# A change to a kernel

A Trainium2 kernel in Tile. Each change is traced through the code before it is run; then its result is given, and at the end why.

## The inputs

From the reference program:

~~~python
D_MODEL = 2048
BATCH = 1
SEQ = 256
DEPTH = 1
PE_DIM = 256
MIX_WIDTH = D_MODEL
ML_WIDTH = MIX_WIDTH // 2
ML_HEADS = 4
ML_DV = ML_WIDTH // ML_HEADS
ML_DQK = ML_DV // 2
ML_QK = ML_HEADS * ML_DQK
ML_CONV = 4
ML_CHUNK = 64
HG_WIDTH = MIX_WIDTH - ML_WIDTH
HG_EXPAND = 128
HG_HEADS = HG_WIDTH // HG_EXPAND
HG_DV = HG_WIDTH // HG_HEADS
HG_FDIM = HG_HEADS * HG_EXPAND
HG_CHUNK = 64
EPS = 1e-6
SPLIT_SIZES = (ML_QK, ML_QK, ML_WIDTH, ML_WIDTH, ML_WIDTH, ML_HEADS, ML_HEADS,
               HG_FDIM, HG_FDIM, HG_WIDTH, HG_WIDTH)
IN_COLS = sum(SPLIT_SIZES)
PLE_DIM = 256
CHUNK = 128
SGU_GROUPS = 8
SGU_GROUP_DIM = 128
SGU_WIDTH = SGU_GROUPS * SGU_GROUP_DIM
SB_HEADS = 8
SB_HEAD_DIM = 128
SB_WIDTH = SB_HEADS * SB_HEAD_DIM
Q_BLOCK = 128
FFN_HIDDEN = ((8 * D_MODEL + 3 * 256 - 1) // (3 * 256)) * 256
IN_COLS_2 = 2 * SGU_WIDTH + 3 * SB_WIDTH + 2 * D_MODEL
_drawn_inputs = setup_inputs
def setup_inputs(seed=0):
    out = dict(first_inputs(seed))
    for name, value in second_inputs(seed + 1).items():
        if name != "x":
            out[name + "_2"] = value
    return out
def setup_inputs(seed=0):
    import zlib
    import numpy as np
    out = dict(_drawn_inputs(seed))
    spreads = {}
    factors = {'conv_b': 8.0,
     'ml_b_i': 64.0,
     'ml_norm_w': 5.791,
     'hg_norm_w': 3.029,
     'pe_norm_w': 6.096,
     'sgu_norm_g_2': 5.029,
     'q_norm_g_2': 8.0,
     'k_norm_g_2': 8.0,
     'ple_norm_g_2': 25.233,
     'b_s_2': 2.701}
    for name, (base, spread) in spreads.items():
        noise = np.random.default_rng([zlib.crc32(name.encode()), seed]).standard_normal(out[name].shape)
        drawn = base * np.exp(spread * noise) if base else spread * noise
        out[name] = __import__('jax').numpy.asarray(drawn.astype(out[name].dtype))
    for name, factor in factors.items():
        out[name] = (out[name] * factor).astype(out[name].dtype)
    return out
~~~

## The kernel

This version passes the check below. Parts that the changes do not touch are left out, as marked.

~~~python
from contextlib import ExitStack
import numpy as np
import concourse.bacc as _bacc
import concourse.bass as bass
import concourse.tile as _tile
from concourse import mybir
from concourse.bass_utils import run_bass_kernel_spmd
F32 = mybir.dt.float32
F32R = mybir.dt.float32r
U8 = mybir.dt.uint8
AF = mybir.ActivationFunctionType
ALU = mybir.AluOpType
AX = mybir.AxisListType
D = 2048
S = 256
KD = D // 128
EPS = 1e-6
FFN = 5632
NBLK = FFN // 512
SLOT = 1036
QSCALE = 128.0 ** -0.5
CST = {}
_o = 0
for _n, _w in (
    ("norm", 16), ("fin", 16), ("attn", 16), ("pe", 16), ("ffn", 16), ("ple", 16),
    ("mln", 8), ("hgn", 8), ("cw", 32), ("cb", 8), ("lb", 16), ("qg", 1), ("kg", 1), ("sg", 8),
):
    CST[_n] = (_o, _w)
    _o += _w
NCST = _o
def emit(tc, a, stages="ABCDEFGH", dbg=None):
    nc = tc.nc
    ctx = ExitStack()
    with ctx:
        _emit(tc, nc, ctx, a, stages, dbg or (lambda name, ap: None))
def _emit(tc, nc, ctx, a, stages, dbg):
    PE, ACT, DVE, POOL = nc.tensor, nc.scalar, nc.vector, nc.gpsimd
    const = ctx.enter_context(tc.tile_pool(name="const", bufs=1))
    wraw = ctx.enter_context(tc.tile_pool(name="wraw", bufs=3))
    wsp = ctx.enter_context(tc.tile_pool(name="wsp", bufs=3))
    slots = ctx.enter_context(tc.tile_pool(name="slots", bufs=24))
    bigs = ctx.enter_context(tc.tile_pool(name="bigs", bufs=4))
    tiny = ctx.enter_context(tc.tile_pool(name="tiny", bufs=4))
    psm = ctx.enter_context(tc.tile_pool(name="psm", bufs=4, space=bass.MemoryType.PSUM))
    psa = ctx.enter_context(tc.tile_pool(name="psa", bufs=4, space=bass.MemoryType.PSUM))
    cnt = [0]
    def nm(s):
        cnt[0] += 1
        return f"{s}{cnt[0]}"
    def slot(shape, dt=F32):
        return slots.tile([128] + list(shape), dt, tag="slot", name=nm("slot"))
    def big(shape, dt=F32):
        return bigs.tile([128] + list(shape), dt, tag="big", name=nm("big"))
    def small(n, p=128, tag="t32"):
        return tiny.tile([p, n], F32, tag=tag, name=nm("tiny"))
    def mmps():
        return psm.tile([128, 512], F32, tag="mm", name=nm("mm"))
    def aux(shape=(512,), p=128):
        return psa.tile([p] + list(shape), F32, tag="aux", name=nm("aux"))
    def bc(ap, n, axis):
        ap = ap.unsqueeze(axis)
        shape = list(ap.shape)
        shape[axis] = n
        return ap.to_broadcast(shape)
    def split_chunk(raw, n, ncols, k0, first):
        hi = wsp.tile([128, n, ncols], F32R, tag="hi", name=nm("hi"))
        lo = wsp.tile([128, n, ncols], F32R, tag="lo", name=nm("lo"))
        ACT.copy(hi, raw[:, k0:k0 + n])
        DVE.tensor_tensor(lo, raw[:, k0:k0 + n], hi.bitcast(F32), op=ALU.subtract)
        return hi, lo
    def units_of(w, g, ncols, nk, fine=False):
        nu = nk // 4 if nk >= 4 else 1
        per = min(nk, 4)
        for u in (range(nu) if not isinstance(g, tuple) else g[1]):
            gi = g if not isinstance(g, tuple) else g[0]
            with tc.high_priority():
                raw = wraw.tile([128, per, ncols], F32, tag="raw", name=nm("raw"))
                src = w[gi, u].rearrange("p (k n) -> p k n", n=ncols)
                if fine and u == 0:
                    for k in range(per):
                        nc.sync.dma_start(out=raw[:, k], in_=src[:, k])
                else:
                    nc.sync.dma_start(out=raw, in_=src)
            step = 1 if (fine and u == 0) else 2
            for k0 in range(0, per, step):
                with tc.high_priority():
                    hi, lo = split_chunk(raw, step, ncols, k0, False)
                for k in range(step):
                    yield u * 4 + k0 + k, hi[:, k], lo[:, k]
    class Act:
        def __init__(self, nk):
            self.hi = [None] * (nk // 4 if nk >= 4 else 1)
            self.lo = [None] * len(self.hi)
        def get(self, k):
            return self.hi[k // 4][:, k % 4], self.lo[k // 4][:, k % 4]
        def new(self, c, n=4):
            self.hi[c] = slot([n, 256], F32R)
            self.lo[c] = slot([n, 256], F32R)
            return self.hi[c], self.lo[c]
    def group(w, g, act, nk, ncols=512, T=False, fine=False, base=0):
        ps = [mmps(), mmps()]
        us = list(g[1]) if isinstance(g, tuple) else None
        n = 0
        total = nk if us is None else len(us) * 4
        for k, wh, wl in units_of(w, g, ncols, nk, fine):
            xh, xl = act.get(k - base)
            s, e = n == 0, n == total - 1
            n += 1
            if T:
                for c in range(ncols // 128):
                    o = ps[c // 2][:, (c % 2) * 256:(c % 2) * 256 + 256]
                    cs = slice(c * 128, c * 128 + 128)
                    st = s and c % 2 == 0
                    PE.matmul(o, lhsT=wh[:, cs], rhs=xh, start=st, stop=False)
                    PE.matmul(o, lhsT=wh[:, cs], rhs=xl, start=False, stop=False)
                    PE.matmul(o, lhsT=wl[:, cs], rhs=xh, start=False, stop=e and c % 2 == 1)
            else:
                for t in range(2):
                    ts = slice(t * 128, t * 128 + 128)
                    o = ps[t][:, 0:ncols]
                    PE.matmul(o, lhsT=xh[:, ts], rhs=wh, start=s, stop=False)
                    PE.matmul(o, lhsT=xh[:, ts], rhs=wl, start=False, stop=False)
                    PE.matmul(o, lhsT=xl[:, ts], rhs=wh, start=False, stop=e)
        return ps
    act = {}
    xT = Act(16)
    cst = const.tile([128, NCST], F32, name="cst")
    nc.gpsimd.dma_start(out=cst, in_=a["cst"])
    def cc(n, i=0, w=1):
        return cst[:, CST[n][0] + i:CST[n][0] + i + w]
    def load_act(act, c, src, n, gain=None):
        raw = slot([n, 256])
        nc.sync.dma_start(out=raw, in_=src.rearrange("p (k t) -> p k t", t=256))
        hi, lo = act.new(c, n)
        if gain is None:
            ACT.copy(hi, raw)
            DVE.tensor_tensor(lo, raw, hi.bitcast(F32), op=ALU.subtract)
        else:
            for k in range(n):
                gk = cc(gain, c * 4 + k)
                ACT.activation(hi[:, k], raw[:, k], AF.Copy, scale=gk)
                DVE.scalar_tensor_tensor(lo[:, k], raw[:, k], gk, hi[:, k].bitcast(F32),
                                         op0=ALU.mult, op1=ALU.subtract)
    res = [const.tile([128, D], F32, name=f"res{t}") for t in range(2)]
    with tc.high_priority():
        load_act(xT, 0, a["xT"][0], 4, "norm")
    ones = const.tile([128, 128], F32, name="ones")
    POOL.memset(ones, 1.0)
    ident = const.tile([128, 128], F32, name="ident")
    POOL.affine_select(out=ident, in_=ones, pattern=[[-1, 128]], compare_op=ALU.is_equal,
                       fill=0.0, base=0, channel_multiplier=1)
    upper = const.tile([128, 128], F32, name="upper")
    POOL.affine_select(out=upper, in_=ones, pattern=[[1, 128]], compare_op=ALU.is_ge,
                       fill=0.0, base=0, channel_multiplier=-1)
    strict = const.tile([128, 128], F32, name="strict")
    POOL.affine_select(out=strict, in_=ones, pattern=[[1, 128]], compare_op=ALU.is_ge,
                       fill=0.0, base=-1, channel_multiplier=-1)
    nones = const.tile([128, 128], F32, name="nones")
    POOL.memset(nones, -1.0)
    nlower = const.tile([128, 128], F32, name="nlower")
    POOL.affine_select(out=nlower, in_=nones, pattern=[[-1, 128]], compare_op=ALU.is_ge,
                       fill=0.0, base=-1, channel_multiplier=1)
    nhalf = const.tile([128, 1], F32, name="nhalf")
    POOL.memset(nhalf, -0.5)
    negsel = const.tile([4, 4, 128], F32, name="negsel")
    POOL.affine_select(out=negsel, in_=bc(nones[0:4], 4, 1), pattern=[[-1, 4], [0, 128]],
                       compare_op=ALU.is_equal, fill=0.0, base=0, channel_multiplier=1)
    LV = (1, 2, 4, 8, 16, 32, 64)
    bmask = const.tile([128, len(LV), 64], U8, name="bmask")
    for i, h in enumerate(LV):
        nb = 64 // h
        m = tiny.tile([128, 64], F32, tag="m64", name=nm("m64"), bufs=2)
        m3 = m.rearrange("p (b i) -> p b i", i=h)
        POOL.affine_select(out=m3, in_=ones[:, 0:64].rearrange("p (b i) -> p b i", i=h),
                           pattern=[[-2 * h, nb], [0, h]], compare_op=ALU.is_ge,
                           fill=0.0, base=0, channel_multiplier=1)
        POOL.affine_select(out=m3, in_=m3, pattern=[[2 * h, nb], [0, h]], compare_op=ALU.is_ge,
                           fill=0.0, base=h - 1, channel_multiplier=-1)
        POOL.tensor_copy(bmask[:, i], m)
    rmask = const.tile([128, 4, 64], F32, name="rmask")
    POOL.memset(rmask, 1.0)
    POOL.memset(rmask[:, :, 0:1], 0.0)
    ifb = const.tile([128, 8], F32, name="ifb")
    nc.gpsimd.dma_start(out=ifb, in_=a["ifb"].to_broadcast([128, 8]))
    def rsqrt_mean(out, ss, n):
        ms = small(out.shape[-1])
        ms = ms[:, 0:out.shape[-1]]
        DVE.tensor_scalar(ms, ss, 1.0 / n, EPS, op0=ALU.mult, op1=ALU.add)
        POOL.tensor_tensor(out, ms, nhalf.to_broadcast(list(out.shape)), op=ALU.pow)
    def row_stats(parts):
        ss = small(2)
        DVE.tensor_reduce(ss, parts, axis=AX.X, op=ALU.add)
        r = const.tile([128, 2], F32, name=nm("rstd"))
        rsqrt_mean(r, ss, D)
        return r
    def bcast_row(r):
        dg = tiny.tile([128, 2, 128], F32, tag="dg", name=nm("dg"), bufs=1)
        for t in range(2):
            DVE.tensor_scalar(dg[:, t], ident, r[:, t:t + 1], None, op0=ALU.mult)
        p = aux()
        PE.matmul(p[:, 0:256], lhsT=ones, rhs=dg.rearrange("p a b -> p (a b)"), start=True, stop=True)
        rb = const.tile([128, 256], F32, name=nm("rb"))
        DVE.tensor_copy(rb, p[:, 0:256])
        return rb
    def new_parts():
        return const.tile([128, 2, 4], F32, name=nm("parts"))
    def square_sum(out, src):
        junk = tiny.tile([128, 512], F32, tag="junk", name=nm("junk"), bufs=2)
        ACT.activation(junk, src, AF.Square, accum_out=out)
    def transpose_split(act, c, srcs, gain=None, gi=0, n=4):
        hi, lo = act.new(c, n)
        for k0 in range(0, n, 2):
            p = aux([2, 256])
            for k in range(2):
                for t in range(2):
                    PE.transpose(p[:, k, t * 128:t * 128 + 128],
                                 srcs[t][:, (k0 + k) * 128:(k0 + k) * 128 + 128], ident)
            if gain is None:
                ACT.copy(hi[:, k0:k0 + 2], p)
                DVE.tensor_tensor(lo[:, k0:k0 + 2], p, hi[:, k0:k0 + 2].bitcast(F32), op=ALU.subtract)
            else:
                for k in range(2):
                    gk = cc(gain, gi + k0 + k)
                    ACT.activation(hi[:, k0 + k], p[:, k], AF.Copy, scale=gk)
                    DVE.scalar_tensor_tensor(lo[:, k0 + k], p[:, k], gk, hi[:, k0 + k].bitcast(F32),
                                             op0=ALU.mult, op1=ALU.subtract)
    def head_rstd(src, nh, dh):
        sq = tiny.tile([128, nh, dh], F32, tag="junk", name=nm("sq"), bufs=2)
        ACT.activation(sq, src, AF.Square)
        ss = small(nh, tag="hss")
        DVE.tensor_reduce(ss, sq, axis=AX.X, op=ALU.add)
        r = small(nh, tag="hrs")
        rsqrt_mean(r, ss, dh)
        return r
    wA, wV = a["w_a"], a["w_v"]
    ps = group(wA, 0, xT, 16, T=True, fine=True) if False else None
    first = True
    def a_rest():
        with tc.high_priority():
            for c in range(1, 4):
                load_act(xT, c, a["xT"][c], 4, "norm")
        for t in range(2):
            nc.gpsimd.dma_start(out=res[t], in_=a["x"][t * 128:t * 128 + 128, :])
    a_rest()
    pp = new_parts()
    for t in range(2):
        for n in range(4):
            square_sum(pp[:, t, n:n + 1], res[t][:, n * 512:n * 512 + 512])
    rs1 = row_stats(pp)
    rb1 = bcast_row(rs1)
    rb1b = bc(rb1, 2, 1)
    lbt = const.tile([128, 8], F32, name="lbt")
    oml = const.tile([128, 8], F32, name="oml")
    l0, l1 = cc("lb", 0, 8), cc("lb", 8, 8)
    lmx = small(8)
    DVE.tensor_tensor(lmx, l0, l1, op=ALU.max)
    le = small(16, tag="t16")
    DVE.tensor_tensor(le[:, 0:8], l0, lmx, op=ALU.subtract)
# ... lines 259 to 265 left out
    DVE.tensor_scalar(oml, lbt, -1.0, 1.0, op0=ALU.mult, op1=ALU.add)
    def evac_T(ps, dst, rb):
        for j in range(2):
            DVE.tensor_tensor(dst[:, 2 * j:2 * j + 2], ps[j].rearrange("p (a b) -> p a b", a=2), rb, op=ALU.mult)
    ft, qt = [], []
    for gi in range(2):
        ps = group(wA, gi, xT, 16, T=True, fine=(gi == 0))
        f = slot([4, 256])
        evac_T(ps, f, rb1b)
        ft.append(f)
    for gi in range(2):
        ps = group(wA, 2 + gi, xT, 16, T=True)
        f = slot([4, 256])
        evac_T(ps, f, rb1b)
        qt.append(f)
    dbg("ft0", ft[0]); dbg("qt0", qt[0])
    AT = []
    def hgrn_scores(hf):
# ... lines 284 to 297 left out
        for t in range(2):
            p = aux([4, 128])
            for h in range(4):
                ts = slice(t * 128, t * 128 + 128)
                PE.matmul(p[:, h], lhsT=kk[:, h, ts], rhs=q[:, h, ts], start=True, stop=True)
            DVE.tensor_tensor(at[:, t], p, bc(ident, 4, 1), op=ALU.mult)
        for i, hl in enumerate(LV):
            nb = 1024 // (2 * hl)
            X = slot([4, 256])
            def v(ap):
                return ap.rearrange("p a b -> p (a b)").rearrange("p (n two h) -> p n two h", two=2, h=hl)
            Xv, cv, kv, qv = v(X), v(c), v(kk), v(q)
            last = cv[:, :, 0, hl - 1:hl]
            if hl < 64:
                xf = X.rearrange("p a b -> p (a b)").rearrange("p (n w) -> p n w", w=2 * hl)
                cf = c.rearrange("p a b -> p (a b)").rearrange("p (n w) -> p n w", w=2 * hl)
                DVE.tensor_tensor(xf, cf, last.to_broadcast([128, nb, 2 * hl]), op=ALU.subtract)
                ACT.activation(Xv[:, :, 1], Xv[:, :, 1], AF.Exp)
            else:
                DVE.tensor_tensor(Xv[:, :, 0], cv[:, :, 0], last.to_broadcast([128, nb, hl]), op=ALU.subtract)
                ACT.activation(Xv[:, :, 1], cv[:, :, 1], AF.Exp)
            ACT.activation(Xv[:, :, 0], Xv[:, :, 0], AF.Exp, scale=-1.0)
# ... lines 320 to 325 left out
                    PE.matmul(p[:, t, h], lhsT=xs,
                              rhs=xs.rearrange("p (n two h) -> p n two h", two=2, h=hl)[:, :, 1],
                              start=True, stop=True)
            dst = at[:, 0:2].rearrange("p t a (n two h) -> p (t a) n two h", two=2, h=hl)[:, :, :, 1]
            DVE.copy_predicated(dst, bc(bmask[:, i].rearrange("p (n h) -> p n h", h=hl), 8, 1),
                                p.rearrange("p t a (n h) -> p (t a) n h", h=hl))
        X = slot([4, 256])
        adj = small(16, tag="adj")
        adv = adj.rearrange("p (a b) -> p a b", b=4)
        cend = c.rearrange("p a (n w) -> p a n w", w=64)[:, :, :, 63]
        DVE.tensor_tensor(adv[:, :, 0], cend[:, :, 0], cend[:, :, 1], op=ALU.add)
        DVE.tensor_copy(adv[:, :, 1], cend[:, :, 1])
        DVE.memset(adv[:, :, 2], 0.0)
        DVE.tensor_copy(adv[:, :, 3], cend[:, :, 2])
        X4 = X.rearrange("p a (n w) -> p a n w", w=64)
        c4 = c.rearrange("p a (n w) -> p a n w", w=64)
        DVE.tensor_tensor(X4[:, :, 0:2], c4[:, :, 0:2], bc(adv[:, :, 0:2], 64, 3), op=ALU.subtract)
        DVE.tensor_tensor(X4[:, :, 2:4], c4[:, :, 2:4], bc(adv[:, :, 2:4], 64, 3), op=ALU.add)
        ACT.activation(X[:, :, 0:128], X[:, :, 0:128], AF.Exp, scale=-1.0)
        ACT.activation(X[:, :, 128:256], X[:, :, 128:256], AF.Exp)
# ... lines 346 to 356 left out
    for gi in range(2):
        ps = group(wA, 4 + gi, xT, 16)
# ... lines 359 to 361 left out
    def hgrn_out(hf):
        at = AT[hf]
        for t in range(2):
            p = aux([4, 128])
            for h in range(4):
                vs = slice((4 * hf + h) * 128, (4 * hf + h) * 128 + 128)
                if t == 0:
                    PE.matmul(p[:, h], lhsT=at[:, 0, h], rhs=i_nat[0][:, vs], start=True, stop=True)
                else:
                    PE.matmul(p[:, h], lhsT=at[:, 2, h], rhs=i_nat[0][:, vs], start=True, stop=False)
                    PE.matmul(p[:, h], lhsT=at[:, 1, h], rhs=i_nat[1][:, vs], start=False, stop=True)
            y = yb[t][:, hf * 512:hf * 512 + 512].rearrange("p (a b) -> p a b", b=128)
            ACT.copy(y, p)
            r = head_rstd(y, 4, 128)
            DVE.tensor_tensor(y, y, bc(r, 128, 2), op=ALU.mult)
    for hf in range(2):
        hgrn_out(hf)
    dbg("yb0", yb[0]); dbg("yb1", yb[1])
    qk = []
    for gi in range(2):
        ps = group(wA, 6 + gi, xT, 16, T=True)
        raw = slot([4, 259])
        POOL.memset(raw[:, :, 0:3], 0.0)
        evac_T(ps, raw[:, :, 3:259], rb1b)
        acc = slot([4, 256])
        for h in range(4):
            ch = gi * 4 + h
            DVE.tensor_scalar(acc[:, h], raw[:, h, 0:256], cc("cw", ch), None, op0=ALU.mult)
            for j in range(1, 4):
                DVE.scalar_tensor_tensor(acc[:, h], raw[:, h, j:j + 256], cc("cw", 8 * j + ch), acc[:, h],
                                         op0=ALU.mult, op1=ALU.add)
        for h in range(4):
# ... lines 394 to 398 left out
    ifp = const.tile([128, 2, 8], F32, name="ifp")
    for t in range(2):
        POOL.memset(vml[t][:, :, 256:257], 1.0)
    for gi in range(3):
        ps = group(wV, gi, xT, 16, ncols=344)
# ... lines 404 to 414 left out
    def mlstm():
        fp = ifp[:, :, 4:8]
        lf = const.tile([128, 2, 4], F32, name="lf")
        t1 = const.tile([128, 2, 4], F32, name="lft")
# ... lines 419 to 423 left out
        PE.matmul(p[:, 0], lhsT=upper, rhs=lf[:, 0], start=True, stop=True)
        PE.matmul(p[:, 1], lhsT=ones, rhs=lf[:, 0], start=True, stop=False)
        PE.matmul(p[:, 1], lhsT=upper, rhs=lf[:, 1], start=False, stop=True)
        B = const.tile([128, 2, 4], F32, name="Bc")
        DVE.tensor_copy(B, p)
        cj = const.tile([128, 2, 4], F32, name="cj")
        DVE.tensor_tensor(cj, ifp[:, :, 0:4], B, op=ALU.subtract)
        p2 = aux([256], p=4)
        for t in range(2):
            PE.transpose(p2[:, t * 128:t * 128 + 128], cj[:, t], ident)
        cT = tiny.tile([4, 256], F32, tag="cT", name="cT", bufs=1)
        DVE.tensor_copy(cT, p2)
        MT = tiny.tile([4, 256], F32, tag="MT", name="MT", bufs=1)
        DVE.tensor_tensor_scan(MT, cT, cT, initial=0.0, op0=ALU.max, op1=ALU.max)
        p3 = aux([2, 4])
        for t in range(2):
            PE.transpose(p3[:, t], MT[:, t * 128:t * 128 + 128], ident[0:4, 0:4])
        em = const.tile([128, 2, 4], F32, name="em")
        DVE.tensor_tensor(em, p3, B, op=ALU.add)
        ACT.activation(em, em, AF.Exp, scale=-1.0)
        W = big([4, 384])
        for h in range(4):
            p = aux([512])
            PE.matmul(p[:, 0:256], lhsT=negsel[:, h], rhs=MT, start=True, stop=True)
            DVE.tensor_scalar(W[:, h, 0:256], p[:, 0:256], cj[:, 0, h:h + 1], 0.0, op0=ALU.add, op1=ALU.min)
            DVE.tensor_scalar(W[:, h, 256:384], p[:, 128:256], cj[:, 1, h:h + 1], 0.0, op0=ALU.add, op1=ALU.min)
# ... lines 450 to 459 left out
        for t in range(2):
            for h in range(4):
# ... lines 462 to 468 left out
                ACT.activation(dn, p[:, 256:257], AF.Abs)
                DVE.tensor_tensor(dn, dn, em[:, t, h:h + 1], op=ALU.max)
                rc = small(1, tag="rc")
                DVE.reciprocal(rc, dn)
                ACT.activation(ha[t][:, h], p[:, 0:256], AF.Copy, scale=rc)
            for h2 in range(2):
                y = ha[t][:, 2 * h2:2 * h2 + 2]
                r = head_rstd(y, 2, 256)
                DVE.tensor_tensor(y, y, bc(r, 256, 2), op=ALU.mult)
    mlstm()
    dbg("ha0", ha[0]); dbg("ha1", ha[1])
    yT = Act(16)
    for gi in range(2):
        ps = group(wA, 8 + gi, xT, 16)
        sg = slot([2, 512])
        for t in range(2):
            ACT.activation(sg[:, t], ps[t], AF.Silu, scale=rs1[:, t:t + 1])
            y = yb[t][:, gi * 512:gi * 512 + 512]
            DVE.tensor_tensor(y, y, sg[:, t], op=ALU.mult)
        transpose_split(yT, 2 + gi, [yb[t][:, gi * 512:gi * 512 + 512] for t in range(2)], "hgn", gi * 4)
    for gi in range(2):
        ps = group(wA, 10 + 2 * gi, xT, 16)
        so = slot([2, 512])
        hv = [ha[t].rearrange("p a b -> p (a b)")[:, gi * 512:gi * 512 + 512] for t in range(2)]
        for t in range(2):
            ACT.activation(so[:, t], ps[t], AF.Sigmoid, scale=rs1[:, t:t + 1])
            DVE.tensor_tensor(hv[t], hv[t], so[:, t], op=ALU.mult)
        ps = group(wA, 11 + 2 * gi, xT, 16)
        sz = slot([2, 512])
        for t in range(2):
            ACT.activation(sz[:, t], ps[t], AF.Silu, scale=rs1[:, t:t + 1])
            DVE.tensor_tensor(hv[t], hv[t], sz[:, t], op=ALU.mult)
        transpose_split(yT, gi, hv, "mln", gi * 4)
    dbg("ya0", ha[0]); dbg("yb0g", yb[0])
    if "B" not in stages:
        return
    pp = new_parts()
    hT = Act(16)
    for n in range(4):
        ps = group(a["w_out"], (n, (2, 3, 0, 1)), yT, 16)
        for t in range(2):
            r = res[t][:, n * 512:n * 512 + 512]
            DVE.tensor_tensor(r, r, ps[t], op=ALU.add)
            square_sum(pp[:, t, n:n + 1], r)
        transpose_split(hT, n, [res[t][:, n * 512:n * 512 + 512] for t in range(2)], "pe", n * 4)
    rsC = row_stats(pp)
    dbg("h1", res[0])
    if "C" not in stages:
        return
    pT = Act(2)
    load_act(pT, 0, a["pT"], 2)
    pp, pp2 = new_parts(), new_parts()
    x2T = Act(16)
    for n in range(4):
        ps = group(a["w_pe"], n, pT, 2)
        e = slot([2, 512])
        for t in range(2):
            ACT.copy(e[:, t], ps[t])
        ps = group(a["w_pg"], n, hT, 16)
        fw = tiny.tile([128, 512], F32, tag="fw", name=nm("fw"), bufs=1)
        nc.gpsimd.dma_start(out=fw, in_=a["fin"][:, n * 512:n * 512 + 512].to_broadcast([128, 512]))
        g = slot([2, 512])
        for t in range(2):
            r = res[t][:, n * 512:n * 512 + 512]
            ACT.activation(g[:, t], ps[t], AF.Sigmoid, scale=rsC[:, t:t + 1])
            DVE.tensor_tensor(g[:, t], g[:, t], e[:, t], op=ALU.mult)
            DVE.tensor_tensor(r, r, g[:, t], op=ALU.add)
            square_sum(pp[:, t, n:n + 1], r)
            DVE.tensor_tensor(r, r, fw, op=ALU.mult)
            square_sum(pp2[:, t, n:n + 1], r)
        transpose_split(x2T, n, [res[t][:, n * 512:n * 512 + 512] for t in range(2)], "attn", n * 4)
    rsF = row_stats(pp)
    ss2 = small(2)
# ... lines 542 to 544 left out
    rs2 = const.tile([128, 2], F32, name="rs2")
    rsqrt_mean(rs2, ss2, D)
    rsD = const.tile([128, 2], F32, name="rsD")
# ... lines 548 to 550 left out
    for t in range(2):
        DVE.tensor_scalar(res[t], res[t], rsF[:, t:t + 1], None, op0=ALU.mult)
    dbg("x2", res[0])
    if "D" not in stages:
        return
    wD = a["w_d"]
    qkT = {}
    for wi, (name, gain) in enumerate((("q", "qg"), ("k", "kg"))):
        gcol = cc(gain)
        if name == "q":
            gq = const.tile([128, 1], F32, name="gq")
            DVE.tensor_scalar(gq, gcol, QSCALE, None, op0=ALU.mult)
            gcol = gq
        for gi in range(2):
            ps = group(wD, 2 * wi + gi, x2T, 16)
            q = slot([2, 4, 128])
            for t in range(2):
                ACT.activation(q[:, t].rearrange("p a b -> p (a b)"), ps[t], AF.Copy, scale=rsD[:, t:t + 1])
                r = head_rstd(q[:, t], 4, 128)
                DVE.tensor_tensor(q[:, t], q[:, t], bc(r, 128, 2), op=ALU.mult)
            o = slot([4, 256])
            for h0 in (0, 2):
# ... lines 573 to 579 left out
    for gi in range(2):
        ps = group(wD, 4 + gi, x2T, 16)
# ... lines 582 to 585 left out
    def stick(b):
        q, k = qkT["q", b], qkT["k", b]
        Z, E, N = big([4, 384]), big([4, 384]), big([4, 384])
# ... lines 589 to 609 left out
        hi, lo = ybT.new(b)
        for h0 in (0, 2):
            p = aux([2, 256])
            for h in range(2):
                vs = slice((4 * b + h0 + h) * 128, (4 * b + h0 + h) * 128 + 128)
                PE.matmul(p[:, h], lhsT=vatt[0][:, vs], rhs=E[:, h0 + h, 0:256], start=True, stop=False)
                PE.matmul(p[:, h, 128:256], lhsT=vatt[1][:, vs], rhs=E[:, h0 + h, 256:384], start=False, stop=True)
            ACT.copy(hi[:, h0:h0 + 2], p)
            DVE.tensor_tensor(lo[:, h0:h0 + 2], p, hi[:, h0:h0 + 2].bitcast(F32), op=ALU.subtract)
# ... lines 619 to 621 left out
    wsT = slot([8, 128])
    nc.gpsimd.dma_start(out=wsT, in_=a["wsT"].rearrange("p (g t) -> p g t", t=128))
    DVE.tensor_tensor(wsT, wsT, bc(upper, 8, 1), op=ALU.mult)
    bsr = slot([8, 128])
    nc.gpsimd.dma_start(out=bsr.rearrange("p a b -> p (a b)"), in_=a["bs"].to_broadcast([128, 1024]))
    mixT = []
    for gi in range(2):
        ps = group(wD, 6 + gi, x2T, 16)
        v = slot([2, 4, 128])
        for t in range(2):
            ACT.activation(v[:, t].rearrange("p a b -> p (a b)"), ps[t], AF.Gelu_apprx_tanh, scale=rsD[:, t:t + 1])
            r = head_rstd(v[:, t], 4, 128)
            DVE.tensor_tensor(v[:, t], v[:, t], bc(r, 128, 2), op=ALU.mult)
        m = slot([4, 256])
        for g0 in (0, 2):
# ... lines 637 to 641 left out
            for g in range(2):
                gg = 4 * gi + g0 + g
                DVE.scalar_tensor_tensor(m[:, g0 + g].rearrange("p (c t) -> p c t", c=2),
                                         p[:, g].rearrange("p (c t) -> p c t", c=2), cc("sg", gg),
                                         bc(bsr[:, gg], 2, 1), op0=ALU.mult, op1=ALU.add)
        mixT.append(m)
    yaT = Act(8)
    for gi in range(2):
        ps = group(wD, 8 + gi, x2T, 16, T=True)
        u = slot([4, 256])
        evac_T(ps, u, rbDb)
        ACT.activation(u, u, AF.Gelu_apprx_tanh)
        DVE.tensor_tensor(u, u, mixT[gi], op=ALU.mult)
        hi, lo = yaT.new(gi)
        ACT.copy(hi, u)
        DVE.tensor_tensor(lo, u, hi.bitcast(F32), op=ALU.subtract)
    dbg("yaT", yaT.hi[0].bitcast(F32))
    if "E" not in stages:
        return
    mT = Act(16)
    for n in range(4):
        sig = []
        for j in range(2):
            ps = group(wD, 10 + 4 * j + n, x2T, 16)
            s = slot([2, 512])
            for t in range(2):
                ACT.activation(s[:, t], ps[t], AF.Sigmoid, scale=rsD[:, t:t + 1])
            sig.append(s)
        ps = group(a["w_ua"], n, yaT, 8)
        for t in range(2):
            DVE.tensor_tensor(sig[0][:, t], ps[t], sig[0][:, t], op=ALU.mult)
        ps = group(a["w_ub"], n, ybT, 8)
        for t in range(2):
            DVE.tensor_tensor(sig[1][:, t], ps[t], sig[1][:, t], op=ALU.mult)
            DVE.tensor_tensor(sig[0][:, t], sig[0][:, t], sig[1][:, t], op=ALU.add)
        transpose_split(mT, n, [sig[0][:, t] for t in range(2)])
    if "F" not in stages:
        return
    pp = new_parts()
    h3T = Act(16)
    for n in range(4):
        ps = group(a["w_o"], n, mT, 16)
        for t in range(2):
            r = res[t][:, n * 512:n * 512 + 512]
            DVE.tensor_tensor(r, r, ps[t], op=ALU.add)
            square_sum(pp[:, t, n:n + 1], r)
        transpose_split(h3T, n, [res[t][:, n * 512:n * 512 + 512] for t in range(2)], "ffn", n * 4)
    rsG = row_stats(pp)
    rbG = bcast_row(rsG)
    rbGb = bc(rbG, 2, 1)
    dbg("x3", res[0])
    if "G" not in stages:
        return
    pp = new_parts()
    h4T = Act(16)
    for lo_b, hi_b in ((0, 6), (6, NBLK)):
        hid = Act(4 * (hi_b - lo_b))
        for b in range(lo_b, hi_b):
            ps = group(a["w_fg"], b, h3T, 16, T=True)
            s = slot([4, 256])
            evac_T(ps, s, rbGb)
            ACT.activation(s, s, AF.Silu)
            DVE.tensor_tensor(s, s, bc(rbG, 4, 1), op=ALU.mult)
            ps = group(a["w_fu"], b, h3T, 16, T=True)
            for j in range(2):
                sj = s[:, 2 * j:2 * j + 2]
                DVE.tensor_tensor(sj, ps[j].rearrange("p (a b) -> p a b", a=2), sj, op=ALU.mult)
            hi, lo = hid.new(b - lo_b)
            ACT.copy(hi, s)
            DVE.tensor_tensor(lo, s, hi.bitcast(F32), op=ALU.subtract)
        last = hi_b == NBLK
        for n in range(4):
            ps = group(a["w_fo"], (n, tuple(range(lo_b, hi_b))), hid, 44, base=4 * lo_b)
            for t in range(2):
                r = res[t][:, n * 512:n * 512 + 512]
                DVE.tensor_tensor(r, r, ps[t], op=ALU.add)
                if last:
                    square_sum(pp[:, t, n:n + 1], r)
            if last:
                transpose_split(h4T, n, [res[t][:, n * 512:n * 512 + 512] for t in range(2)], "ple", n * 4)
    rsH = row_stats(pp)
    dbg("x4", res[0])
    if "H" not in stages:
        return
    p2T = Act(2)
    load_act(p2T, 0, a["p2T"], 2)
    for n in range(4):
        ps = group(a["w_pl"], n, p2T, 2)
        e = slot([2, 512])
        for t in range(2):
            ACT.copy(e[:, t], ps[t])
        ps = group(a["w_plg"], n, h4T, 16)
        g = slot([2, 512])
        for t in range(2):
            r = res[t][:, n * 512:n * 512 + 512]
            ACT.activation(g[:, t], ps[t], AF.Sigmoid, scale=rsH[:, t:t + 1])
            DVE.tensor_tensor(g[:, t], g[:, t], e[:, t], op=ALU.mult)
            DVE.tensor_tensor(g[:, t], r, g[:, t], op=ALU.add)
            nc.sync.dma_start(out=a["out"][t * 128:t * 128 + 128, n * 512:n * 512 + 512], in_=g[:, t])
def _pack(w, cols):
    k = w.shape[0]
    nk = k // 128
    per = min(nk, 4)
    out = []
    for c0, c1 in cols:
        b = w[:, c0:c1].reshape(nk // per, per, 128, c1 - c0).transpose(0, 2, 1, 3)
        out.append(b.reshape(nk // per, 128, per * (c1 - c0)))
    return np.ascontiguousarray(np.stack(out))
def _pack_t(x):
    nk = x.shape[1] // 128
    per = min(nk, 4)
    b = x.T.reshape(nk // per, per, 128, x.shape[0]).transpose(0, 2, 1, 3)
    return np.ascontiguousarray(b.reshape(nk // per, 128, per * x.shape[0]))
def _c512(starts):
    return [(s, s + 512) for s in starts]
# ... lines 757 to 767 left out
    hq, hf, hi, hg = 4104, 5128, 6152, 7176
# ... lines 769 to 790 left out
    def col(v):
        return v.reshape(-1, 128).T
# ... lines 793 to 800 left out
def build(arrays, stages="ABCDEFGH", dbg=None):
    nc = _bacc.Bacc("TRN2", target_bir_lowering=False, num_devices=1)
    a = {}
    for n, v in arrays.items():
        a[n] = nc.dram_tensor(n, v.shape, mybir.dt.from_np(v.dtype), kind="ExternalInput").ap()
    a["out"] = nc.dram_tensor("out", (S, D), F32, kind="ExternalOutput").ap()
    with _tile.TileContext(nc) as tc:
        emit(tc, a, stages, dbg(nc) if dbg else None)
    return nc
def kernel(**inputs):
    arrays = layout(inputs)
    nc = build(arrays)
    if not nc.is_finalized():
        nc.finalize()
    r = run_bass_kernel_spmd(nc, [arrays], core_ids=[0])
    return np.asarray(r.results[0]["out"]).reshape(1, S, D)
~~~

## The check

Each version is built for the chip and then run in the instruction-level simulator with its race detector on. The run must end, and the outputs must be finite and agree with the reference within bounds. A version can fail by a data race, a semaphore race, a deadlock, NaN or inf, wrong values, a read of memory that it has not written, or a refusal by the build. The simulator fills memory that was never written with NaN and refuses most reads of bytes that still belong to an earlier tile. Tile gives a tile its slot at its first write; tiles of one tag take their slots in the order in which the code first writes them, while other ready work may be reordered; a deadlock over slots is found when the kernel is built. The race detector takes semaphore waits and drains, with what follows from them, as order. Queue order serves between TensorE's matmuls and transposes, except in the row-tile case below; on another engine it does not order a compute instruction's write after an earlier compute instruction's read, whatever the distance. It also counts as data races, when nothing orders them, two engines on one PSUM bank and 32-partition quadrant, reads included; two matmuls from different row tiles of one tiling mode into one bank and quadrant; and two Pool instructions in which different Q7 cores both read or both write the same 16 partitions, the cores being counted from each operand's start partition. A wait on an engine's compute instruction covers its earlier compute instructions. Most reads of SBUF or PSUM bytes last written under another tensor's name are refused, padding included.

## Change 1, to the kernel above

~~~diff
--- before.py
+++ after.py
@@ -38,7 +38,8 @@
     const = ctx.enter_context(tc.tile_pool(name="const", bufs=1))
     wraw = ctx.enter_context(tc.tile_pool(name="wraw", bufs=3))
     wsp = ctx.enter_context(tc.tile_pool(name="wsp", bufs=3))
-    slots = ctx.enter_context(tc.tile_pool(name="slots", bufs=24))
+    slots = ctx.enter_context(tc.tile_pool(name="slots", bufs=22))
+    tmps = ctx.enter_context(tc.tile_pool(name="tmps", bufs=3))
     bigs = ctx.enter_context(tc.tile_pool(name="bigs", bufs=4))
     tiny = ctx.enter_context(tc.tile_pool(name="tiny", bufs=4))
     psm = ctx.enter_context(tc.tile_pool(name="psm", bufs=4, space=bass.MemoryType.PSUM))
@@ -49,6 +50,8 @@
         return f"{s}{cnt[0]}"
     def slot(shape, dt=F32):
         return slots.tile([128] + list(shape), dt, tag="slot", name=nm("slot"))
+    def tmp(shape, dt=F32):
+        return tmps.tile([128] + list(shape), dt, tag="tmp", name=nm("tmp"))
     def big(shape, dt=F32):
         return bigs.tile([128] + list(shape), dt, tag="big", name=nm("big"))
     def small(n, p=128, tag="t32"):
@@ -68,7 +71,7 @@
         ACT.copy(hi, raw[:, k0:k0 + n])
         DVE.tensor_tensor(lo, raw[:, k0:k0 + n], hi.bitcast(F32), op=ALU.subtract)
         return hi, lo
-    def units_of(w, g, ncols, nk, fine=False):
+    def units_of(w, g, ncols, nk, fine=False, hook=None):
         nu = nk // 4 if nk >= 4 else 1
         per = min(nk, 4)
         for u in (range(nu) if not isinstance(g, tuple) else g[1]):
@@ -81,6 +84,8 @@
                         nc.sync.dma_start(out=raw[:, k], in_=src[:, k])
                 else:
                     nc.sync.dma_start(out=raw, in_=src)
+            if hook is not None:
+                hook(u + 1)
             step = 1 if (fine and u == 0) else 2
             for k0 in range(0, per, step):
                 with tc.high_priority():
@@ -89,7 +94,7 @@
                     yield u * 4 + k0 + k, hi[:, k], lo[:, k]
     class Act:
         def __init__(self, nk):
-            self.hi = [None] * (nk // 4 if nk >= 4 else 1)
+            self.hi = [None] * max(nk // 4, 1)
             self.lo = [None] * len(self.hi)
         def get(self, k):
             return self.hi[k // 4][:, k % 4], self.lo[k // 4][:, k % 4]
@@ -97,12 +102,12 @@
             self.hi[c] = slot([n, 256], F32R)
             self.lo[c] = slot([n, 256], F32R)
             return self.hi[c], self.lo[c]
-    def group(w, g, act, nk, ncols=512, T=False, fine=False, base=0):
+    def group(w, g, act, nk, ncols=512, T=False, fine=False, base=0, hook=None):
         ps = [mmps(), mmps()]
         us = list(g[1]) if isinstance(g, tuple) else None
         n = 0
         total = nk if us is None else len(us) * 4
-        for k, wh, wl in units_of(w, g, ncols, nk, fine):
+        for k, wh, wl in units_of(w, g, ncols, nk, fine, hook):
             xh, xl = act.get(k - base)
             s, e = n == 0, n == total - 1
             n += 1
@@ -129,7 +134,7 @@
     def cc(n, i=0, w=1):
         return cst[:, CST[n][0] + i:CST[n][0] + i + w]
     def load_act(act, c, src, n, gain=None):
-        raw = slot([n, 256])
+        raw = tmp([n, 256])
         nc.sync.dma_start(out=raw, in_=src.rearrange("p (k t) -> p k t", t=256))
         hi, lo = act.new(c, n)
         if gain is None:
@@ -233,14 +238,14 @@
         rsqrt_mean(r, ss, dh)
         return r
     wA, wV = a["w_a"], a["w_v"]
-    ps = group(wA, 0, xT, 16, T=True, fine=True) if False else None
-    first = True
     def a_rest():
-        with tc.high_priority():
-            for c in range(1, 4):
+        for t in range(2):
+            nc.sync.dma_start(out=res[t], in_=a["x"][t * 128:t * 128 + 128, :])
+    def load_x_chunk(c):
+        if c < 4:
+            with tc.high_priority():
                 load_act(xT, c, a["xT"][c], 4, "norm")
-        for t in range(2):
-            nc.gpsimd.dma_start(out=res[t], in_=a["x"][t * 128:t * 128 + 128, :])
+    ps0 = group(wA, 0, xT, 16, T=True, fine=True, hook=load_x_chunk)
     a_rest()
     pp = new_parts()
     for t in range(2):
@@ -269,7 +274,7 @@
             DVE.tensor_tensor(dst[:, 2 * j:2 * j + 2], ps[j].rearrange("p (a b) -> p a b", a=2), rb, op=ALU.mult)
     ft, qt = [], []
     for gi in range(2):
-        ps = group(wA, gi, xT, 16, T=True, fine=(gi == 0))
+        ps = ps0 if gi == 0 else group(wA, gi, xT, 16, T=True)
         f = slot([4, 256])
         evac_T(ps, f, rb1b)
         ft.append(f)
@@ -303,7 +308,7 @@
             DVE.tensor_tensor(at[:, t], p, bc(ident, 4, 1), op=ALU.mult)
         for i, hl in enumerate(LV):
             nb = 1024 // (2 * hl)
-            X = slot([4, 256])
+            X = tmp([4, 256])
             def v(ap):
                 return ap.rearrange("p a b -> p (a b)").rearrange("p (n two h) -> p n two h", two=2, h=hl)
             Xv, cv, kv, qv = v(X), v(c), v(kk), v(q)
@@ -329,7 +334,7 @@
             dst = at[:, 0:2].rearrange("p t a (n two h) -> p (t a) n two h", two=2, h=hl)[:, :, :, 1]
             DVE.copy_predicated(dst, bc(bmask[:, i].rearrange("p (n h) -> p n h", h=hl), 8, 1),
                                 p.rearrange("p t a (n h) -> p (t a) n h", h=hl))
-        X = slot([4, 256])
+        X = tmp([4, 256])
         adj = small(16, tag="adj")
         adv = adj.rearrange("p (a b) -> p a b", b=4)
         cend = c.rearrange("p a (n w) -> p a n w", w=64)[:, :, :, 63]
@@ -380,7 +385,7 @@
     qk = []
     for gi in range(2):
         ps = group(wA, 6 + gi, xT, 16, T=True)
-        raw = slot([4, 259])
+        raw = tmp([4, 259])
         POOL.memset(raw[:, :, 0:3], 0.0)
         evac_T(ps, raw[:, :, 3:259], rb1b)
         acc = slot([4, 256])
@@ -480,7 +485,7 @@
     yT = Act(16)
     for gi in range(2):
         ps = group(wA, 8 + gi, xT, 16)
-        sg = slot([2, 512])
+        sg = tmp([2, 512])
         for t in range(2):
             ACT.activation(sg[:, t], ps[t], AF.Silu, scale=rs1[:, t:t + 1])
             y = yb[t][:, gi * 512:gi * 512 + 512]
@@ -488,13 +493,13 @@
         transpose_split(yT, 2 + gi, [yb[t][:, gi * 512:gi * 512 + 512] for t in range(2)], "hgn", gi * 4)
     for gi in range(2):
         ps = group(wA, 10 + 2 * gi, xT, 16)
-        so = slot([2, 512])
+        so = tmp([2, 512])
         hv = [ha[t].rearrange("p a b -> p (a b)")[:, gi * 512:gi * 512 + 512] for t in range(2)]
         for t in range(2):
             ACT.activation(so[:, t], ps[t], AF.Sigmoid, scale=rs1[:, t:t + 1])
             DVE.tensor_tensor(hv[t], hv[t], so[:, t], op=ALU.mult)
         ps = group(wA, 11 + 2 * gi, xT, 16)
-        sz = slot([2, 512])
+        sz = tmp([2, 512])
         for t in range(2):
             ACT.activation(sz[:, t], ps[t], AF.Silu, scale=rs1[:, t:t + 1])
             DVE.tensor_tensor(hv[t], hv[t], sz[:, t], op=ALU.mult)
@@ -502,6 +507,8 @@
     dbg("ya0", ha[0]); dbg("yb0g", yb[0])
     if "B" not in stages:
         return
+    pT = Act(2)
+    load_act(pT, 0, a["pT"], 2)
     pp = new_parts()
     hT = Act(16)
     for n in range(4):
@@ -515,19 +522,17 @@
     dbg("h1", res[0])
     if "C" not in stages:
         return
-    pT = Act(2)
-    load_act(pT, 0, a["pT"], 2)
     pp, pp2 = new_parts(), new_parts()
     x2T = Act(16)
     for n in range(4):
         ps = group(a["w_pe"], n, pT, 2)
-        e = slot([2, 512])
+        e = tmp([2, 512])
         for t in range(2):
             ACT.copy(e[:, t], ps[t])
         ps = group(a["w_pg"], n, hT, 16)
         fw = tiny.tile([128, 512], F32, tag="fw", name=nm("fw"), bufs=1)
         nc.gpsimd.dma_start(out=fw, in_=a["fin"][:, n * 512:n * 512 + 512].to_broadcast([128, 512]))
-        g = slot([2, 512])
+        g = tmp([2, 512])
         for t in range(2):
             r = res[t][:, n * 512:n * 512 + 512]
             ACT.activation(g[:, t], ps[t], AF.Sigmoid, scale=rsC[:, t:t + 1])
@@ -563,7 +568,7 @@
             gcol = gq
         for gi in range(2):
             ps = group(wD, 2 * wi + gi, x2T, 16)
-            q = slot([2, 4, 128])
+            q = tmp([2, 4, 128])
             for t in range(2):
                 ACT.activation(q[:, t].rearrange("p a b -> p (a b)"), ps[t], AF.Copy, scale=rsD[:, t:t + 1])
                 r = head_rstd(q[:, t], 4, 128)
@@ -627,7 +632,7 @@
     mixT = []
     for gi in range(2):
         ps = group(wD, 6 + gi, x2T, 16)
-        v = slot([2, 4, 128])
+        v = tmp([2, 4, 128])
         for t in range(2):
             ACT.activation(v[:, t].rearrange("p a b -> p (a b)"), ps[t], AF.Gelu_apprx_tanh, scale=rsD[:, t:t + 1])
             r = head_rstd(v[:, t], 4, 128)
@@ -648,7 +653,7 @@
     yaT = Act(8)
     for gi in range(2):
         ps = group(wD, 8 + gi, x2T, 16, T=True)
-        u = slot([4, 256])
+        u = tmp([4, 256])
         evac_T(ps, u, rbDb)
         ACT.activation(u, u, AF.Gelu_apprx_tanh)
         DVE.tensor_tensor(u, u, mixT[gi], op=ALU.mult)
@@ -663,7 +668,7 @@
         sig = []
         for j in range(2):
             ps = group(wD, 10 + 4 * j + n, x2T, 16)
-            s = slot([2, 512])
+            s = tmp([2, 512])
             for t in range(2):
                 ACT.activation(s[:, t], ps[t], AF.Sigmoid, scale=rsD[:, t:t + 1])
             sig.append(s)
@@ -698,7 +703,7 @@
         hid = Act(4 * (hi_b - lo_b))
         for b in range(lo_b, hi_b):
             ps = group(a["w_fg"], b, h3T, 16, T=True)
-            s = slot([4, 256])
+            s = tmp([4, 256])
             evac_T(ps, s, rbGb)
             ACT.activation(s, s, AF.Silu)
             DVE.tensor_tensor(s, s, bc(rbG, 4, 1), op=ALU.mult)
@@ -710,6 +715,9 @@
             ACT.copy(hi, s)
             DVE.tensor_tensor(lo, s, hi.bitcast(F32), op=ALU.subtract)
         last = hi_b == NBLK
+        if last:
+            p2T = Act(2)
+            load_act(p2T, 0, a["p2T"], 2)
         for n in range(4):
             ps = group(a["w_fo"], (n, tuple(range(lo_b, hi_b))), hid, 44, base=4 * lo_b)
             for t in range(2):
@@ -723,15 +731,13 @@
     dbg("x4", res[0])
     if "H" not in stages:
         return
-    p2T = Act(2)
-    load_act(p2T, 0, a["p2T"], 2)
     for n in range(4):
         ps = group(a["w_pl"], n, p2T, 2)
-        e = slot([2, 512])
+        e = tmp([2, 512])
         for t in range(2):
             ACT.copy(e[:, t], ps[t])
         ps = group(a["w_plg"], n, h4T, 16)
-        g = slot([2, 512])
+        g = tmp([2, 512])
         for t in range(2):
             r = res[t][:, n * 512:n * 512 + 512]
             ACT.activation(g[:, t], ps[t], AF.Sigmoid, scale=rsH[:, t:t + 1])
~~~

### Trace

1. Hunks in diff order.
- Pools: `slots` goes from 24 to 22 buffers, and pool `tmps` (3 buffers, tag "tmp") is added.
- `tmp()` is a new helper.
- `units_of`/`group` gain `hook`, called with `u + 1` after each weight DMA.
- `Act.__init__` uses `max(nk // 4, 1)`.
- `load_act` takes its `raw` from `tmp`.
- The dead `ps`/`first` lines go. `a_rest` moves the `res` loads to `nc.sync`. `load_x_chunk` loads xT chunks 1 to 3, and `ps0` is computed early.
- `X` (two places), `raw [4,259]`, `sg`, `so`, `sz`, `e`, `g`, `q`, `v`, `u`, `s` and the FFN `s` move to "tmp".
- The pT load moves before stage B, and the p2T load moves before the last FFN down projection.

2. `Act`: nk=16 gives 4, nk=2 gives 1, nk=8 gives 2, 24 gives 6 and 20 gives 5. The old expression gave the same lengths.

3. Hook. Is each xT chunk written before it is read? Chunk 0 is loaded ahead of `ps0` by `load_act(xT, 0, ...)`. At u=0, `hook(1)` runs before the first `yield`, so `hi[1]` exists when k=4 is reached. At u=2, `hook(3)` fills the last chunk. At u=3, `hook(4)` fails `c < 4` and does nothing. `act.get(k)` therefore never meets None. Gains come from `cst`, whose DMA is issued before either. Closed.

4. `ps0` in PSUM. It holds two of the four "mm" banks until `evac_T(ps, f, rb1b)`. That waits on `rb1`, which comes from `res`, `row_stats` and an "aux" bank, none of which needs "mm". The group with gi=1 takes the other two banks, and the evacuation of gi=0 is coded before gi=2. No cycle. In T mode `st = s and c % 2 == 0` is untouched, so each bank is cleared once per group.

5. `res` on `nc.sync`: a plain f32 DMA into SBUF is legal there. Tile orders `square_sum` after it by its semaphore, and nothing else touched `res` earlier. Closed.

6. Tag "tmp", three slots. Does any place need a fourth while three are held?
- Stage E: `sig` holds two per n. At the next n, the first s takes the third slot and the second waits for a `sig` of the previous n, whose last reader is coded earlier.
- Stage C: `e` and `g` are two per n.
- FFN: one `s` per block.
- Stage H: `e` and `g`; the output DMA releases `g`.
- The `load_act` raw is read only by its own copy/subtract.
No cycle appears in the printed lines. The parts of hgrn_scores and stick left out cannot be counted.

7. Tag "slot" with 22.
- Stage E is the tightest printed place: x2T 8 + yaT 4 + ybT 4 = 16, plus mT 6 after n=2 is 22. At n=3 the sigmoid and up groups write no "slot" tile. x2T's last read, `group(wD, 10 + 4 * j + n, x2T, 16)`, precedes the mT allocation, so x2T's slots free up. It fits exactly.
- Stage G: h3T 8 + hid 12 = 20; the second half has hid 10 + p2T 2 + h4T 8 = 20, h3T being done.
- Stage B: yT 8 + pT 2 + hT 8 = 18. yb and ha have their last reads before it, and even two slots for each only reach 22.
- Stage C: hT 8 + pT 2 + x2T 8 = 18.
The peak of stage A depends on left-out lines of hgrn_scores and mlstm.

8. Space. All pools are entered on one ExitStack, so they coexist. The buffer total rises by one while the passing version uses 24 large slots, so a byte sum is due, per partition, rounding to 32 bytes.
- const: cst has 178 columns, 736. res 16384. Six 128-column matrices 3072. nhalf 32, negsel 2048, bmask 448, rmask 1024, ifb 32. Six parts 192. Five rstd plus rs2 and rsD 224. rb1 and rbG 2048. lbt/oml 64, ifp 64, lf/lft/Bc/cj/em 160, gq 32. Sum 26560. A third `rb` for `rbDb`, built in left-out lines, would likely add 1024: 27584.
- wraw: 3 × 8192 = 24576.
- wsp: hi and lo, 2 × 3 × 4096 = 24576.
- bigs: [4,384] is 6144, × 4 = 24576.
- tiny: junk 2 × 2048, fw 2048, dg 1024, cT 1024, MT 1024, m64 512, t16 256, adj 256, t32/hss/hrs/rc 512. Sum 10752.
All but slots and tmps: 26560 + 24576 × 3 + 10752 = 111040, or 112064 with the third `rb`.

9. Before: 24 × 4160 (`[4, 259]` is 4144) = 99840, total 210880 to 211904. The Trainium skill gives 224 KiB per partition less 16 KiB of DMA-descriptor scratch, about 208 KiB or 212992 bytes. The old version fits with 1 to 2 KiB to spare.

10. After: the largest "tmp" tile is `raw = tmp([4, 259])`, so tmps is 3 × 4160 = 12480. The slots are at least 4096 each, since `[4, 256]` and the Act tiles stay there: 22 × 4096 = 90112. Together 102592, which is 2752 more than before. Total 213632 without the third `rb`, 214656 with it. If the vml tiles, written at column 256 of four heads, are slots of `[4, 257]`, the slots cost 4128 each and another 704 bytes are needed.

11. Could rounding rescue it? Dropping all padding saves about 24 on cst, 28 on nhalf, 28 on gq, 168 on the rstd-like tiles, 48 on tmps and some 240 on hss/hrs/rc: about 540. That gives about 213090 without the third `rb`, and about 214110 with it. Both stay above 212992, the first barely. Left-out tiles such as `dn` can only add. The narrow point is whether the usable figure is exactly 208 KiB, as the skill says "≈".

12. Weighing. Hook order, PSUM, slot counts and the moved loads close on printed lines. Ranked first is the space total, which is met at the build on every schedule: one extra buffer of about 4 KiB against a margin of 1 to 2 KiB, with the shrink of "slot" from 4160 to 4096 or 4128 giving back too little. The forecast is a refusal for lack of SBUF. The remaining chance of a pass rests on a limit slightly larger than 208 KiB.

Verdict before the run: the build refuses it (chance of passing: 29 in 100).

### Result

The version was refused by the build.

~~~text
ValueError: Not enough space for pool "tiny" with 10.625 kb per partition, max_allocated=0 in MemoryType.SB. There was 8.03125 kb per partition left
  Pool allocated at kernel.py:44
  line 818, in kernel: nc = build(arrays)
  line 814, in build: emit(tc, a, stages, dbg(nc) if dbg else None)
  line 34, in emit: with ctx:
~~~

## Trying a fix

Step 10 found it: "tiny" needs 10.625 KiB and 8.03125 KiB is left, 2656 bytes short. The third `tmps` buffer costs 4160. In code order stage E has 22 `slots` tiles live but only two "tmp" tiles, so `tmps` is the pool to shrink.

~~~diff
--- before.py
+++ after.py
@@ -40,5 +40,5 @@
     wsp = ctx.enter_context(tc.tile_pool(name="wsp", bufs=3))
     slots = ctx.enter_context(tc.tile_pool(name="slots", bufs=22))
-    tmps = ctx.enter_context(tc.tile_pool(name="tmps", bufs=3))
+    tmps = ctx.enter_context(tc.tile_pool(name="tmps", bufs=2))
     bigs = ctx.enter_context(tc.tile_pool(name="bigs", bufs=4))
     tiny = ctx.enter_context(tc.tile_pool(name="tiny", bufs=4))
~~~

One buffer less returns 4160 bytes, which leaves 1504 spare after "tiny". The new risk is a cycle over two "tmp" slots. Stages C, E and H hold two at once, and each next tile waits only for readers coded earlier. Stage E keeps 22 plus 2, as the old 24 did. The peak of "slot" in stage A rests on left-out lines and is the main doubt; it likely stays below 22. Chance of passing: 86 in 100.

The patched version passed the check.

The run confirms that two "tmp" buffers fit and that neither tag deadlocks over its slots; the patched version was not run on a chip. The forecast's stage A peak "likely stays below 22" was a guess at left-out lines: the pass shows that 22 buffers suffice, not that the peak is lower. The patch cures the fault. It gives up the third buffer; the rest of the change stays.

## Why change 1 failed

All pools entered on the one ExitStack coexist, so each must fit in what the pools before it leave. The build's message shows that rule. A pool reserves, for each tag, the tag's buffer count times its widest tile, whatever is live at a given moment, so a cycle-free slot count says nothing about space. Before the change one pool of 24 buffers served the long-lived and the short-lived tiles alike. Stage E's long-lived tiles, 22 at their peak, and its short-lived ones fitted in it, with no buffer held back for one kind. The change turned those 24 buffers into 22 and 3, and the extra one needs more bytes than were free.

On a chip. The build refuses this version, so no program exists and nothing reaches a chip.

The trace in hindsight. The forecast was right, and steps 8 to 10 decided it by adding bytes against the 208 KiB limit. Step 8's "Sum 10752" is right for the items it lists but low for the pool: the message puts "tiny" at 10.625 KiB, which is 10880, and the missing 128 bytes are likely four 32-byte buffers for the left-out `dn`. Step 9 is false in "with 1 to 2 KiB to spare", and step 12 repeats that margin: step 10's growth of 2752 bytes against the shortfall of 2656 leaves 96 bytes on the printed sizes, or 800 with slots of `[4, 257]`. Step 6's claim of no cycle in `tmps` was not tested by the refused build, which stopped first; the patched version passes with only two buffers there, which supports it. It also passes with 22 slots, which settles that they suffice for stage A, the point that step 7 left open. The refusal settles step 11's doubt: no slack beyond the limit saved it. The third `rb` in steps 8 and 10 rested on left-out lines, as did vml's shape.

To carry over. When a change adds an SBUF pool or a tag, raises a buffer count or widens the widest tile of a tag, add the bytes of all the pools that coexist, taking for each tag its buffer count times its widest tile.
